# A change to a kernel

A Trainium2 kernel in raw Bass. Each change is traced through the code before it is run; then its result is given, and at the end why.

## The inputs

From the reference program:

~~~python
D_MODEL = 1024
BATCH = 1
SEQ = 1024
DEPTH = 2
DEC_BATCH = 1
DEC_SEQ = 64
PAST_LEN = 1024
CHUNK = 64
D_MIX = D_MODEL
A_WIDTH = D_MIX // 2
A_BLOCKS = 8
A_BLOCK_W = A_WIDTH // A_BLOCKS
CONV_W = 4
LRU_C = 8.0
B_HEAD_DIM = 64
B_WIDTH = D_MIX // 4
B_HEADS = B_WIDTH // B_HEAD_DIM
IDX_HEADS = 8
IDX_DIM = 32
TOPK_MAX = 256
C_HALF = 32
C_HEAD_DIM = 2 * C_HALF
C_WIDTH = D_MIX // 4
C_HEADS = C_WIDTH // C_HEAD_DIM
Q_BLOCK = 128
EPS = 1e-6
IN_SIZES = (A_WIDTH, A_WIDTH, B_WIDTH, B_WIDTH, B_WIDTH, B_WIDTH, IDX_HEADS * IDX_DIM, IDX_DIM, IDX_HEADS,
            C_WIDTH, C_WIDTH, C_WIDTH, C_WIDTH)
D_IN = sum(IN_SIZES)
kernel_name = 'hybrid_rglru_dsa_diffattn_stream_step'
~~~

The reference program's inputs, by name, type and shape:

~~~text
x_prompt: float32 [1, 1024, 1024]
x_sample: float32 [1, 64, 1024]
cache_a_conv: float32 [2, 1, 3, 512]
state_a_h: float32 [2, 1, 512]
cache_b_k: float32 [2, 1, 1024, 4, 64]
cache_b_v: float32 [2, 1, 1024, 4, 64]
cache_b_kidx: float32 [2, 1, 1024, 32]
cache_c_k: float32 [2, 1, 1024, 4, 64]
cache_c_v: float32 [2, 1, 1024, 4, 64]
norm_pre: float32 [2, 1024]
norm_post: float32 [2, 1024]
w_in: float32 [2, 1024, 3368]
w_out: float32 [2, 1024, 1024]
a_conv_w: float32 [2, 4, 512]
a_conv_b: float32 [2, 512]
a_rg_w: float32 [2, 8, 64, 64]
a_rg_b: float32 [2, 512]
a_in_w: float32 [2, 8, 64, 64]
a_in_b: float32 [2, 512]
a_lambda: float32 [2, 512]
c_lam_q1: float32 [2, 32]
c_lam_k1: float32 [2, 32]
c_lam_q2: float32 [2, 32]
c_lam_k2: float32 [2, 32]
c_subln: float32 [2, 64]
~~~

## The kernel

This version passes the check below. Parts that the changes do not touch are left out, as marked.

~~~python
import concourse.bass as bass
from concourse import mybir
from contextlib import ExitStack
DEPTH = 2
P = 128
DM = 1024
KT = DM // P
NPR, NSA = 1024, 64
N = NPR + NSA
NT = 9
SAMPLE = NT - 1
PAST = 1024
AW = 512
AJ = AW // P
TAPS = 4
AXW = (TAPS - 1) + NPR + (TAPS - 1) + NSA
ACW = AXW - (TAPS - 1)
AS0 = NPR + TAPS - 1
HB, DB = 4, 64
HC, DC = 4, 64
CHALF = 32
HI, DI = 8, 32
TOPK = 256
EPS = 1e-6
LRU_C = 8.0
BW = 256
UW = 256
BANK = 512
LOWEST = -3.4028234663852886e38
MASKED = -1e30
UNITS = ["iq", "ik", "ax0", "ax1", "ag0", "ag1", "ck", "cq", "bk", "bq", "bv", "bg", "cv", "cg"]
RING = 2
C_CONVW, C_CONVB, C_RB, C_IB, C_LAM, C_BUF, C_H0 = 0, 16, 20, 24, 28, 32, 44
C_GPRE, C_INIT, C_LAMV, C_SUB = 48, 56, 58, 58 + 4 * CHALF
C_N = C_SUB + DC
def rows(t):
    return P if t < SAMPLE else NSA
def width(t):
    return P * (t + 1) if t < SAMPLE else PAST + NSA
def pieces(w):
    return [(c, min(BANK, w - c)) for c in range(0, w, BANK)]
def even_pieces(w):
    n = -(-w // BANK)
    assert w % (2 * n) == 0 or w == PAST + NSA
    return [(c, BANK * i, min(-(-w // n) + -(-w // n) % 2, w - c)) for i, c in
            enumerate(range(0, w, -(-w // n) + -(-w // n) % 2))]
SCORED = [t for t in range(NT) if width(t) > TOPK]
# ... lines 48 to 51 left out
SCW = _at
IXW = SCW // 2 + N
ORDER = [2, SAMPLE, 3, 0, 1, 4, 5, 6, 7]
BITS = 31
SPLITS = [8, 8, BITS - 16]
FIRST_PROJ = 3
BACKLOG = 4
YTR = 2
def schedule():
    units = [(t, kind, h) for t in ORDER for kind in "CB" for h in range(4)]
    steps = []
    per = 8
    waiting = []
    finish = []
    def qk(i):
        return [("qk", i, m) for m in range(2 if units[i][1] == "C" else 1)]
    def some_proj():
        if not waiting:
            return []
        n, q = waiting.pop(0)
        return [("proj", n, q)] + ([("square", n)] if q == 3 else [])
    steps += qk(0)
    for i, (t, kind, h) in enumerate(units):
        nk = -(-width(t) // P)
        groups = [("tr", i, g) for g in range(-(-nk // 4))]
        nxt = qk(i + 1) if i + 1 < len(units) else []
        fill = []
        if i >= per * (ORDER.index(SAMPLE) + 1) + FIRST_PROJ and (kind == "C" or len(waiting) > BACKLOG):
            fill = some_proj()
        steps += nxt[:1]
        pv = [("pv", i - 1)] if i else []
        if len(groups) == 1:
            steps += pv
        if finish:
            steps.append(("rows", finish.pop(0)))
        steps += nxt[1:] + fill + groups[:1]
        if fill and fill[-1][0] == "square":
            finish.append(fill[-1][1])
        if len(groups) > 1:
            steps += pv
        steps += groups[1:]
        if i % per == YTR and i >= per:
# ... lines 94 to 106 left out
ATT, STEPS = schedule()
SLOTJOBS = [("xt", t) for t in range(NT)] + [("fm", "iq", 0), ("fm", "iq", 1), ("fm", "ik", 0), ("iwt",), ("iw",)]
# ... lines 109 to 117 left out
TMG = [(0, 4), (4, 8), (8, 9)]
SLOTJOBS += [("tm", u, g) for u in UNITS[10:] for g in range(len(TMG))]
SLOTJOBS += [s for s in STEPS if s[0] == "qk"]
SLOT = {k: n for n, k in enumerate(SLOTJOBS)}
UNIT_END = {u: ("fm", u, 1) for u in UNITS[:10]} | {u: ("tm", u, 2) for u in UNITS[10:]} | {"ik": ("iwt",)}
MAPS = [s for s in STEPS if s[0] == "qk"]
TJOB = {k: n for n, k in enumerate([s for s in STEPS if s[0] in ("tr", "ytr")])}
def groups_of(i):
    return -(-(-(-width(ATT[i][0]) // P)) // 4)
def build(nc, x0, w_in, acst, gate_w, npost, w_out, ckT, kidxT, vcache,
          y, o_k, o_ik, o_v, o_conv, o_h):
    f32, bf16, i32, u16 = mybir.dt.float32, mybir.dt.bfloat16, mybir.dt.int32, mybir.dt.uint16
    ALU = mybir.AluOpType
    ACT = mybir.ActivationFunctionType
    X = mybir.AxisListType.X
    ctx = ExitStack()
    with ctx:
        f32r = mybir.dt.float32r
        room = [nc.sbuf_base]
        def region(name, cols):
            at = (room[0] + 31) // 32 * 32
            room[0] = at + 4 * cols
            return nc.alloc_sbuf_tensor_at(name, [P, cols], f32, offset=at), at
        def rounded(name, cols, at):
            return nc.alloc_sbuf_tensor_at(name, [P, cols], f32r, offset=at)
        def sb(name, cols, dt=f32):
            at = (room[0] + 31) // 32 * 32
            room[0] = at + cols * (2 if dt == bf16 else 4)
            return nc.alloc_sbuf_tensor_at(name, [P, cols], dt, offset=at)
# ... lines 147 to 151 left out
        r_ix, at_ix = region("r_ix", IXW)
        r_sc, at_sc = region("r_sc", SCW)
# ... lines 154 to 158 left out
        ident = sb("ident", P)
        diagm = sb("diagm", P, bf16)
        chunk = sb("chunk", P, bf16)
# ... lines 162 to 165 left out
        sm = sb("sm", 256)
        smi = sb("smi", 32, i32)
        xnT = r_xn[:, :].rearrange("p (k n) -> p k n", k=KT)
        kTc = r_xn[:, 0:4 * PAST].rearrange("p (c n) -> p c n", c=4)
        vc = r_xn[:, 4 * PAST:8 * PAST].rearrange("p (k n) -> p k n", k=8)
        wo = r_xn[:, 0:KT * DM].rearrange("p (k n) -> p k n", k=KT)
        qk = r_qk[:, :].rearrange("p (c n) -> p c n", c=8)
        QK0 = {"ck": 0, "cq": 2, "bk": 4, "bq": 6}
# ... lines 174 to 188 left out
        ikc = r_sc[:, SCW - PAST:SCW]
        iwT = r_sc[0:HI, SCW - PAST - N:SCW - PAST]
        iqs = [rounded("iqs%d" % b, HI * P, at_vg + 4 * (2 * N + b * HI * P)) for b in range(2)]
        iqp = [rounded("iq_" + b, 2 * N, at_vg + 4 * (2 * N + 2 * HI * P + n * 2 * N)) for n, b in enumerate(("hi", "lo"))]
        iq3 = [a[:, :].rearrange("p (c n) -> p c n", c=2) for a in iqp]
        iqs4 = [a[:, :].rearrange("p (g c n) -> p g c n", g=4, c=2) for a in iqs]
        qpc = r_ix[:, SCW // 2:SCW // 2 + 8 * P].rearrange("p (h m c n) -> p h m c n", h=2, m=2, c=2)
        qpb = r_sc[:, 4 * N:4 * N + 4 * P].rearrange("p (h c n) -> p h c n", h=2, c=2)
        ixh = r_ix[:, :].bitcast(bf16)
        unsel = {t: ixh[:, SC0[t]:SC0[t] + width(t)] for t in SCORED}
        eqs = ixh[:, SCW:SCW + N]
        eqn = r_ix[:, :].bitcast(u16)[:, SCW + N:SCW + 2 * N]
        sc = {t: r_sc[:, SC0[t]:SC0[t] + width(t)] for t in SCORED}
        ex = [r_sc[:, b * N:(b + 1) * N] for b in range(4)]
# ... lines 203 to 215 left out
        sp4, nsp8 = sm[:, 124:128], sm[:, 220:224]
        spt = sm[:, 128:144].rearrange("p (a j) -> p a j", a=4)
        lams = sm[:, 144:148]
        nlam = sm[:, 148:149]
        negm = sm[:, 152:156]
        den = sm[:, 156:160]
        rden = sm[:, 160:164]
        mixc = sm[:, 164:166]
        msc, rsc = sm[:, 168:172], sm[:, 172:176]
        sso, rso = sm[:, 176:178], sm[:, 178:180]
        hl = sm[:, 184:192].rearrange("p (j g) -> p j g", j=AJ)
        cvl = sm[:, 192:216].rearrange("p (j g c) -> p j g c", j=AJ, g=2)
        lamp = sm[:, 216:217]
# ... lines 229 to 232 left out
        ps = ctx.enter_context(nc.psum_tensor("ps", [P, 8 * BANK], f32))
        slot_ap = [ps[:, 0:3 * BANK], ps[:, 3 * BANK:6 * BANK]]
        tbank = ps[:, 6 * BANK:7 * BANK]
        obank = ps[:, 7 * BANK:7 * BANK + DC]
        mixb = ps[:, 2 * BANK:4 * BANK].rearrange("p (s b) -> p s b", s=2)
        SEMS = []
        def sem(name):
            s = ctx.enter_context(nc.semaphore(name))
            SEMS.append(s)
            return s
# ... lines 243 to 253 left out
        pads = sem("pads")
        conv_done, cvl_done = sem("conv_done"), sem("cvl_done")
        sp_e, sp_ready = sem("sp_e"), sem("sp_ready")
        dve_step, pool_step = sem("dve_step"), sem("pool_step")
        tanh_ready, ez_ready, ez1_ready = sem("tanh_ready"), sem("ez_ready"), sem("ez1_ready")
        ikf_ready, high_ready, kc_high, kc_low = sem("ikf_ready"), sem("high_ready"), sem("kc_high"), sem("kc_low")
        qc_ready, qb_ready, qp_zero = sem("qc_ready"), sem("qb_ready"), sem("qp_zero")
        decay_done, gx_done = sem("decay_done"), sem("gx_done")
        m2_ready, root_ready = sem("m2_ready"), sem("root_ready")
        u_ready, h_ready, ya_ready = sem("u_ready"), sem("h_ready"), sem("ya_ready")
        hl_ready = sem("hl_ready")
        sel_ready = sem("sel_ready")
        lam_s, lam_e, lam_ready = sem("lam_s"), sem("lam_e"), sem("lam_ready")
# ... lines 267 to 273 left out
        setup = ctx.enter_context(nc.semaphore("setup"))
        copied = [ctx.enter_context(nc.semaphore("copied%d" % t)) for t in range(NT)]
        with nc.Block() as block:
            @block.sync
            def _(sp):
                for t in range(NT):
                    sp.dma_start(y[P * t:P * t + rows(t), :], x0[P * t:P * t + rows(t), :]).then_inc(copied[t], 16)
            @block.vector
            def _(dve):
                dve.wait_ge(setup, 4)
                idr = r_xn[:, 0:P]
                nc.vector.tensor_copy(idr, ident[:, :]).then_inc(setup, 1)
                dve.wait_ge(setup, 5)
                fold = r_xn[:, P:P + DI]
# ... lines 288 to 298 left out
            @block.gpsimd
            def _(pool):
                nc.gpsimd.memset(ident[:, :], 0.0).then_inc(setup, 1)
                nc.gpsimd.memset(diagm[:, :], 0.0).then_inc(setup, 1)
                nc.gpsimd.memset(mhalf[:, :], -0.5)
                nc.gpsimd.memset(chunk[:, :], 0.0).then_inc(setup, 1)
                pool.wait_ge(setup, 3)
                nc.gpsimd.memset(chunk[0:64, 64:128], 1.0)
                nc.gpsimd.affine_select(out=ident[:, :], in_=ident[:, :], compare_op=ALU.not_equal, fill=1.0,
                                        base=0, pattern=[[-1, P]], channel_multiplier=1).then_inc(setup, 1)
                nc.gpsimd.affine_select(out=diagm[:, :], in_=diagm[:, :], compare_op=ALU.not_equal, fill=MASKED,
                                        base=0, pattern=[[-1, P]], channel_multiplier=1)
        def on_slot(key, w=3 * BANK, r=P):
            slot = slot_ap[SLOT[key] % 2][0:r, :]
            if key[0] == "qk" and ATT[key[1]][0] != SAMPLE and SLOT[key] % 2:
                slot = slot[:, BANK:]
            return slot[:, 0:min(w, slot.shape[1])]
        def wait_filled(eng, key):
            n = SLOT[key]
            eng.wait_ge(filled[n % 2], n // 2 + 1)
        def wait_drained(eng, key):
            n = SLOT[key]
            eng.wait_ge(drained[n % 2], n // 2 + 1)
        def drains(ins, key):
            return ins.then_inc(drained[SLOT[key] % 2], 1)
        def tokens_ready(eng):
            wait_drained(eng, ("tm", UNITS[-1], 1))
            wait_drained(eng, ("tm", UNITS[-1], 2))
        def sample_v(kt, kind, h):
            col = {"B": 0, "C": 2}[kind] * BW + DB * h
            if kt < PAST // P:
                return vc[:, kt, (0 if kind == "B" else BW) + DB * h:(0 if kind == "B" else BW) + DB * (h + 1)], P
            return vg[0:NSA, SAMPLE, col:col + DB], NSA
        def evac_pT(eng, copy, i, g):
            t = ATT[i][0]
            r, w = rows(t), width(t)
            eng.wait_ge(t_filled, TJOB[("tr", i, g)] + 1)
            if i >= 2 and g == 0:
                eng.wait_ge(o_filled, i - 1)
# ... lines 338 to 345 left out
        def combine(dve, link, i, f):
            t, kind, h = ATT[i]
            r, w = rows(t), width(t)
            vec = nc.vector
            maps = 2 if kind == "C" else 1
            for m in range(maps):
                wait_drained(dve, ("qk", i, m))
            d = [den[0:r, (f + m) % 4:(f + m) % 4 + 1] for m in range(2)]
            rr = [rden[0:r, 2 * (i % 2) + m:2 * (i % 2) + m + 1] for m in range(2)]
            if kind == "B":
                vec.reciprocal(rr[0], d[0]).then_inc(comb_ready, 1)
                return
            vec.reciprocal(rr[0], d[0])
            link(vec.reciprocal(rr[1], d[1]))
            cf = mixc[0:r, i % 2:i % 2 + 1]
            link(vec.tensor_scalar(cf, d[0], rr[1], nlam[0:r, :], ALU.mult, ALU.mult))
            e0, e1 = ex[2 * (i % 2)][0:r, 0:w], ex[2 * (i % 2) + 1][0:r, 0:w]
            vec.scalar_tensor_tensor(e0, e1, cf, e0, ALU.mult, ALU.add).then_inc(comb_ready, 1)
        def divide(dve, i, link):
            t, kind, h = ATT[i]
            n, r = i // 8, rows(t)
            vec = nc.vector
            dve.wait_ge(o_filled, i + 1)
            if n >= 2 and kind == "C" and h == 0:
                dve.wait_ge(t_filled, TJOB[("ytr", n - 2)] + 1)
            if kind == "C" and h == 0 and n >= 1:
                dve.wait_ge(y_ready, 2 * n - 1)
            col = (BW if kind == "C" else 0) + DC * h
            yy = yt[n % 2][0:r, col:col + DC]
            vec.tensor_scalar(yy, obank[0:r, :], rden[0:r, 2 * (i % 2):2 * (i % 2) + 1], None,
                              ALU.mult).then_inc(o_drained, 1)
            dve.wait_ge(o_drained, i + 1)
            if kind == "C":
                vec.scalar_tensor_tensor(ysq[0:r, :], yy, 1.0 / DC, yy, ALU.mult, ALU.mult,
                                         accum_out=msc[0:r, h:h + 1]).then_inc(yh_ready, 1)
        with nc.Fori(0, DEPTH) as layer:
            with nc.Block() as block:
                @block.sync
                def _(sp):
                    def load_x(t):
                        r0 = P * t
                        if t >= 2:
                            sp.wait_ge(xs_ready, t - 1)
                        sp.wait_ge(copied[t], 16)
                        sp.dma_start(xt[t % 2][0:rows(t), :], y[r0:r0 + rows(t), :]).then_inc(x_in[t % 2], 16)
                    def load_unit(u):
                        if u >= RING:
                            wait_filled(sp, UNIT_END[UNITS[u - RING]])
                        sp.dma_start(ring[u % RING], w_in[layer, u]).then_inc(w_ready[u % RING], 16)
# ... lines 395 to 414 left out
                    wait_filled(sp, UNIT_END[UNITS[-1]])
                    sp.dma_start(kTc, ckT[layer]).then_inc(kc_in, 16)
                    sp.dma_start(vc, vcache[layer]).then_inc(kc_in, 16)
                    sp.wait_ge(cvl_done, 1)
                    sp.dma_start(o_conv[layer], sm[:, 192:216]).then_inc(stored, 16)
                    sp.wait_ge(hl_ready, 1)
                    sp.dma_start(o_h[layer], sm[:, 184:192]).then_inc(stored, 16)
                    wait_drained(sp, ("fm", "bk", 0))
                    wait_drained(sp, ("fm", "bk", 1))
                    sp.dma_start(o_k[layer, :, 0:2, :], qk[:, 4:6, :]).then_inc(stored, 16)
                    sp.dma_start(o_k[layer, :, 2:4, :], qk[:, 0:2, :]).then_inc(stored, 16)
                    tokens_ready(sp)
                    for n, c in enumerate((0, 2)):
                        sp.dma_start(o_v[layer, n, 0:NPR].rearrange("(t p) n -> p t n", p=P),
                                     vg[:, 0:SAMPLE, c * BW:(c + 1) * BW]).then_inc(stored, 16)
                        sp.dma_start(o_v[layer, n, NPR:N], vg[0:NSA, SAMPLE, c * BW:(c + 1) * BW]).then_inc(stored, 16)
                    last = max(i for i, (t, _, _) in enumerate(ATT) if t == SAMPLE)
                    def finish(n):
                        t = ORDER[n]
                        r, r0 = rows(t), P * t
                        if n >= 1:
                            sp.wait_ge(res_ready, n)
                        sp.dma_start(xres[0:r, :], y[r0:r0 + r, :]).then_inc(xres_in, 16)
                    def store(n):
                        t = ORDER[n]
                        r, r0 = rows(t), P * t
                        sp.wait_ge(res_ready, n + 1)
                        sp.dma_start(y[r0:r0 + r, :], res[0:r, :]).then_inc(y_stored, 16)
                    finish(0)
                    sp.wait_ge(o_filled, last + 1)
                    sp.dma_start(wo, w_out[layer]).then_inc(wo_in, 16)
                    for n in range(NT):
# ... lines 447 to 453 left out
                def _(pool):
                    steps = [0]
                    def link(ins):
                        steps[0] += 1
                        ins.then_inc(pool_step, 1)
                        pool.wait_ge(pool_step, steps[0])
                    nc.gpsimd.memset(r_res[:, :], 0.0).then_inc(wg_zero, 1)
                    for t in range(NT):
                        r = rows(t)
                        pool.wait_ge(ss_ready, t + 1)
                        link(nc.gpsimd.tensor_scalar(rsx[0:r, t:t + 1], ssx[0:r, t:t + 1], 1.0 / DM, EPS,
                                                     ALU.mult, ALU.add))
                        nc.gpsimd.tensor_tensor(rsx[0:r, t:t + 1], rsx[0:r, t:t + 1], mhalf[0:r, 0:1],
                                                ALU.pow).then_inc(rs_ready, 1)
                    pool.wait_ge(cst_in, 16)
                    link(nc.gpsimd.tensor_scalar(sub2[:, :], cst[:, C_SUB:C_SUB + DC],
                                                 cst[:, C_INIT + 1:C_INIT + 2], None, ALU.mult))
                    wait_drained(pool, ("fm", "ax1", 0))
                    wait_drained(pool, ("fm", "ax1", 1))
                    for j in range(AJ):
                        nc.gpsimd.tensor_copy(cvl[:, j, 0, :], ax[j][:, NPR:NPR + 3])
                        ins = nc.gpsimd.tensor_copy(cvl[:, j, 1, :], ax[j][:, AXW - 3:AXW])
                    ins.then_inc(cvl_done, 1)
                    for j in range(AJ):
                        wait_drained(pool, ("ga", j, 1))
                        nc.gpsimd.tensor_tensor(ac[j], ac[j], tw[2 * (j % 2) + 1], ALU.mult).then_inc(gx_done, 1)
                        q = ax[j][:, 0:ACW]
                        pool.wait_ge(tanh_ready, j + 1)
                        nc.gpsimd.tensor_scalar(q, q, 1.0, None, ALU.add).then_inc(ez1_ready, 1)
                        pool.wait_ge(ez1_ready, j + 1)
                        nc.gpsimd.tensor_tensor(q, q, tw[2 * (j % 2)], ALU.mult).then_inc(decay_done, 1)
                    pool.wait_ge(gx_done, AJ)
                    pool.wait_ge(root_ready, 1)
                    for j in range(AJ):
                        nc.gpsimd.tensor_tensor(ac[j], ac[j], tw[j], ALU.mult).then_inc(u_ready, 1)
                    for j in range(AJ):
                        pool.wait_ge(h_ready, 2 * j + 2)
                        if j == 0:
                            wait_drained(pool, ("fm", "ag1", 0))
                            wait_drained(pool, ("fm", "ag1", 1))
                        nc.gpsimd.tensor_tensor(ag[:, j, 0:NPR], ag[:, j, 0:NPR], tw[j][:, 0:NPR], ALU.mult)
                        nc.gpsimd.tensor_tensor(ag[:, j, NPR:N], ag[:, j, NPR:N], tw[j][:, AS0:ACW],
                                                ALU.mult).then_inc(ya_ready, 1)
                    pool.wait_ge(sel_ready, len(SCORED))
                    nc.gpsimd.memset(qpc, 0.0)
                    nc.gpsimd.memset(qpb, 0.0).then_inc(qp_zero, 1)
                    pool.wait_ge(qp_zero, 1)
                    for key in (("fm", "cq", 0), ("fm", "cq", 1), ("fm", "bq", 0), ("fm", "bq", 1)):
                        wait_drained(pool, key)
                    def pad_c(n):
                        t, r = ORDER[n], rows(ORDER[n])
                        if n:
                            wait_filled(pool, ("qk", 8 * n - 5, 1))
                        for g in range(4):
                            rg = slice(CHALF * g, CHALF * (g + 1))
                            ins = nc.gpsimd.tensor_copy(qpc[rg, g // 2, g % 2, :, 0:r],
                                                        qk[rg, QK0["cq"]:QK0["cq"] + 2, P * t:P * t + r])
                            if g < 3:
                                link(ins)
                        ins.then_inc(qc_ready, 1)
                        pool.wait_ge(qc_ready, n + 1)
                    def pad_b(n):
                        t, r = ORDER[n], rows(ORDER[n])
                        if n:
                            wait_filled(pool, ("qk", 8 * n - 1, 0))
                        for g in range(2):
                            rg = slice(DB * g, DB * (g + 1))
                            ins = nc.gpsimd.tensor_copy(qpb[rg, g, :, 0:r],
                                                        qk[rg, QK0["bq"]:QK0["bq"] + 2, P * t:P * t + r])
                            if g < 1:
                                link(ins)
                        ins.then_inc(qb_ready, 1)
                        pool.wait_ge(qb_ready, n + 1)
                    pad_c(0)
                    pad_b(0)
                    for s in STEPS:
                        if s[0] == "qk" and s[2] == 0:
                            if s[1] % 8 == 4 and s[1] // 8 + 1 < NT:
                                pad_c(s[1] // 8 + 1)
                            if s[1] % 8 == 0 and s[1]:
                                pad_b(s[1] // 8)
                        if s[0] == "pv":
                            t, kind, h = ATT[s[1]]
                            if h < 3:
                                continue
                            n, r = s[1] // 8, rows(t)
                            yy = yt[n % 2]
                            pool.wait_ge(o_drained, s[1] + 1)
                            if kind == "C":
                                pool.wait_ge(yh_ready, HC * (n + 1))
                                link(nc.gpsimd.tensor_scalar(rsc[0:r, :], msc[0:r, :], EPS, None, ALU.add))
                                link(nc.gpsimd.tensor_tensor(rsc[0:r, :], rsc[0:r, :], mhalf[0:r, :], ALU.pow))
# ... lines 546 to 557 left out
                        elif s[0] == "square":
                            n = s[1]
                            r = rows(ORDER[n])
                            b = n % 2
                            pool.wait_ge(sso_ready, n + 1)
                            link(nc.gpsimd.tensor_scalar(rso[0:r, b:b + 1], sso[0:r, b:b + 1], 1.0 / DM, EPS,
                                                         ALU.mult, ALU.add))
                            nc.gpsimd.tensor_tensor(rso[0:r, b:b + 1], rso[0:r, b:b + 1], mhalf[0:r, 0:1],
                                                    ALU.pow).then_inc(rso_ready, 1)
                        elif s[0] == "rows":
                            n = s[1]
                            r = rows(ORDER[n])
                            pool.wait_ge(mix_drained, n + 1)
                            pool.wait_ge(xres_in, 16 * (n + 1))
                            nc.gpsimd.tensor_tensor(res[0:r, :], res[0:r, :], xres[0:r, :], ALU.add)\
                              .then_inc(res_ready, 1)
                @block.scalar
                def _(act):
# ... lines 576 to 583 left out
                    act.wait_ge(lam_s, 2)
                    nc.scalar.activation(lams[:, 2:4], lams[:, 0:2], ACT.Exp).then_inc(lam_e, 1)
                    act.wait_ge(sp_e, 1)
                    nc.scalar.activation(spt[:, 1, :], spt[:, 0, :], ACT.Exp, scale=-1.0).then_inc(sp_e, 1)
                    def evac_fm(u, s):
                        key = ("fm", u, s)
# ... lines 590 to 622 left out
                    def stack_out(t, half):
                        key = ("iqs", t, half)
                        r = rows(t)
                        wait_filled(act, key)
                        if t in SCORED[2:] and half == 0:
                            wait_filled(act, ("ix", SCORED[SCORED.index(t) - 2], HI - 1))
                        src = on_slot(key).rearrange("p (g n) -> p g n", g=3)[:, 0:2, 0:2 * r]\
                            .rearrange("p g (c n) -> p g c n", c=2)
                        drains(nc.scalar.activation(iqs4[SCORED.index(t) % 2][:, 2 * half:2 * half + 2, :, 0:r], src,
                                                    ACT.Copy), key)
# ... lines 633 to 660 left out
                    for j in range(AJ):
# ... lines 662 to 674 left out
                        act.wait_ge(conv_done, j + 1)
                        nc.scalar.activation(ax[j][:, 0:ACW], tw[b], ACT.Exp, scale=nsp8[:, j:j + 1]).then_inc(ez_ready, 1)
                        act.wait_ge(ez_ready, j + 1)
                        nc.scalar.activation(tw[b], tw[b], ACT.Tanh, scale=sp4[:, j:j + 1]).then_inc(tanh_ready, 1)
# ... lines 679 to 686 left out
                    for u in UNITS[10:]:
                        for g, (t0, t1) in enumerate(TMG):
# ... lines 689 to 697 left out
                            drains(nc.scalar.activation(vg[0:r, t0:t1, c:c + BW], src, fn), key)
                    act.wait_ge(sel_ready, len(SCORED))
                    nmap = 0
                    for s in STEPS:
                        if s[0] == "qk":
                            i, m = s[1], s[2]
                            t = ATT[i][0]
                            r, w = rows(t), width(t)
                            c = nmap % 4
                            act.wait_ge(negm_ready, nmap + 1)
                            if i >= 2:
                                last = TJOB[("tr", i - 2, groups_of(i - 2) - 1)]
                                act.wait_ge(t_filled, last + 1)
                            ins = nc.scalar.activation(ex[2 * (i % 2) + m][0:r, 0:w], on_slot(s, w, r), ACT.Exp,
                                                       bias=negm[0:r, c:c + 1], accum_out=den[0:r, c:c + 1])
                            drains(ins, s)
                            nmap += 1
                        elif s[0] == "tr" and ATT[s[1]][1] == "C":
                            i, g = s[1], s[2]
                            evac_pT(act, nc.scalar.copy, i, g)
                        elif s[0] == "ytr":
                            n = s[1]
                            t = ORDER[n]
                            r = rows(t)
                            act.wait_ge(t_filled, TJOB[s] + 1)
                            src = tbank.rearrange("p (c n) -> p c n", c=4)[:, :, 0:r]
                            nc.scalar.activation(yTb[:, :, P * t:P * t + r], src, ACT.Copy).then_inc(t_drained, 1)
# ... lines 725 to 735 left out
                def _(dve):
                    steps = [0]
                    def link(ins):
                        steps[0] += 1
                        ins.then_inc(dve_step, 1)
                        dve.wait_ge(dve_step, steps[0])
                    vec = nc.vector
                    dve.wait_ge(cst_in, 16)
# ... lines 744 to 751 left out
                    def scale_x(t):
                        r = rows(t)
                        dve.wait_ge(rs_ready, t + 1)
                        if t >= 2:
                            n = SLOT[("xt", t - 2)]
                            dve.wait_ge(filled[n % 2], n // 2 + 1)
                        vec.tensor_scalar(xs[t % 2][0:r, :], xt[t % 2][0:r, :], rsx[0:r, t:t + 1], None,
                                          ALU.mult).then_inc(xs_ready, 1)
# ... lines 760 to 783 left out
                    vec.tensor_scalar(nsp8, acc, -LRU_C, None, ALU.mult)
                    vec.tensor_scalar(sp4, acc, LRU_C / 2, None, ALU.mult).then_inc(sp_ready, 1)
                    half = slice(64, P)
                    dve.wait_ge(ikc_in, 64)
# ... lines 788 to 825 left out
                    def count(bound, last_inc):
                        for c, t in enumerate(SCORED):
                            b = bound if isinstance(bound, float) else bound[0:rows(t), c:c + 1]
                            ins = vec.tensor_scalar(unsel[t][0:rows(t), :], sc[t][0:rows(t), :], b, None,
                                                    ALU.is_ge, ALU.add, accum_out=cnt[0:rows(t), c:c + 1])
                        return ins
# ... lines 832 to 947 left out
                def _(pe):
                    def wait_free(key):
                        n = SLOT[key]
                        if n >= 2:
                            pe.wait_ge(drained[n % 2], n // 2)
                    def fills(ins, key):
                        ins.then_inc(filled[SLOT[key] % 2], 1)
# ... lines 955 to 963 left out
                    def unit_in(u):
                        n = UNITS.index(u)
                        pe.wait_ge(w_ready[n % RING], 16 * (n // RING + 1))
                        return ring[n % RING]
                    def channels(u, s):
                        key = ("fm", u, s)
                        w = unit_in(u)
                        wait_free(key)
                        for c0, cn in pieces(N):
                            for k in range(KT):
                                ins = nc.tensor.matmul(on_slot(key)[:, c0:c0 + cn], w[:, k, P * s:P * (s + 1)],
                                                       xnT[:, k, c0:c0 + cn], start=(k == 0), stop=(k == KT - 1))
                        fills(ins, key)
# ... lines 977 to 994 left out
                    def stack(t, half):
                        key = ("iqs", t, half)
                        r = rows(t)
                        wait_free(key)
                        for g in (2 * half, 2 * half + 1):
                            rg = slice(DI * g, DI * (g + 1))
                            b0 = BANK * (g % 2)
                            for n, m in enumerate((selh, sell)):
                                ins = nc.tensor.matmul(on_slot(key)[:, b0:b0 + 2 * r], m[rg, :],
                                                       iq3[n][rg, :, P * t:P * t + r], start=(n == 0), stop=(n == 1))
                        fills(ins, key)
                    pe.wait_ge(setup, 14)
                    for key in (("fm", "iq", 0), ("fm", "iq", 1), ("fm", "ik", 0)):
                        wait_drained(pe, key)
                    pe.wait_ge(kc_low, 1)
                    for t in SCORED:
                        r, w = rows(t), width(t)
                        if t == SCORED[0]:
                            stack(t, 0)
                            stack(t, 1)
                        wait_drained(pe, ("iqs", t, 0))
                        wait_drained(pe, ("iqs", t, 1))
                        for h in range(HI):
                            key = ("ix", t, h)
# ... lines 1019 to 1036 left out
                    for u in UNITS[2:6]:
                        channels(u, 0)
                        channels(u, 1)
                    pe.wait_ge(wg_in, 32)
                    for j in range(AJ):
                        pe.wait_ge(conv_done, j + 1)
                        for g in range(2):
                            key = ("ga", j, g)
# ... lines 1045 to 1061 left out
                                        xnT[:, k, P * t:P * t + rows(t)], w[:, k, :], start=(k == 0), stop=(k == KT - 1))
                            fills(ins, key)
                    tokens_ready(pe)
                    nqk = 0
                    seen_sample = False
                    for s in STEPS:
                        if s[0] == "qk":
                            i, m = s[1], s[2]
                            t, kind, h = ATT[i]
                            r, w = rows(t), width(t)
                            if t == SAMPLE and not seen_sample:
                                pe.wait_ge(kc_in, 32)
                                seen_sample = True
                            wait_free(s)
                            if kind == "C":
                                q, kk = qpc[:, h % 2, m, h // 2, 0:r], QK0["ck"] + h // 2
                            else:
                                q, kk = qpb[:, h % 2, h // 2, 0:r], QK0["bk"] + h // 2
                            if h == 0 and m == 0:
                                pe.wait_ge(qc_ready if kind == "C" else qb_ready, i // 8 + 1)
                            cc = (2 if kind == "C" else 0) + h // 2
                            masked = unsel.get(t) if kind == "B" else None
                            if masked is not None:
                                pe.wait_ge(sel_ready, SCORED.index(t) + 1)
                            parts = pieces(w)
                            if t < SAMPLE and masked is None:
                                parts = pieces(w - P) + [(w - P, P)]
                            for c0, cn in parts:
                                if t < SAMPLE:
                                    keys = qk[:, kk, c0:c0 + cn]
                                elif c0 < PAST:
                                    keys = kTc[:, cc, c0:c0 + cn]
                                else:
                                    keys = qk[:, kk, NPR:N]
                                out = on_slot(s)[0:r, c0:c0 + cn]
                                diag = t < SAMPLE and c0 + cn == w and masked is None
                                ins = nc.tensor.matmul(out, q, keys,
                                                       start=True, stop=not (diag or masked is not None))
                                if masked is not None:
                                    ins = nc.tensor.matmul(out, diagm[:, 0:r], masked[:, c0:c0 + cn],
                                                           start=False, stop=True)
                                elif diag:
                                    ins = nc.tensor.matmul(out, diagm[:, :], chunk[:, :], start=False, stop=True)
                            fills(ins, s)
                        elif s[0] == "tr":
                            i, g = s[1], s[2]
                            t = ATT[i][0]
                            r, w = rows(t), width(t)
                            n = TJOB[s]
                            if n:
                                pe.wait_ge(t_drained, n)
                            if g == 0:
                                pe.wait_ge(comb_ready, i + 1)
                            for k in range(4 * g, min(4 * g + 4, -(-w // P))):
                                kn = min(P, w - P * k)
                                ins = nc.tensor.transpose(tbank[0:kn, P * (k - 4 * g):P * (k - 4 * g) + r],
                                                          ex[2 * (i % 2)][0:r, P * k:P * k + kn], ident[0:r, 0:r])
                            ins.then_inc(t_filled, 1)
                        elif s[0] == "pv":
                            i = s[1]
                            t, kind, h = ATT[i]
                            r, w = rows(t), width(t)
                            pe.wait_ge(t_drained, TJOB[("tr", i, groups_of(i) - 1)] + 1)
                            if i:
                                pe.wait_ge(o_drained, i)
                            nk = -(-w // P)
                            for k in range(nk):
# ... lines 1129 to 1136 left out
                        elif s[0] == "ytr":
                            n = s[1]
                            t = ORDER[n]
                            r = rows(t)
                            pe.wait_ge(t_drained, TJOB[s])
                            pe.wait_ge(y_ready, 2 * n + 2)
                            for c in range(4):
                                ins = nc.tensor.transpose(tbank[:, P * c:P * c + r],
                                                          yt[n % 2][0:r, P * c:P * (c + 1)], ident[0:r, 0:r])
                            ins.then_inc(t_filled, 1)
                        elif s[0] == "proj":
# ... lines 1148 to 1150 left out
                            if part == 0:
                                if n:
                                    pe.wait_ge(mix_drained, n)
                                else:
                                    last = 8 * ORDER.index(SAMPLE) + 7
                                    wait_drained(pe, ("qk", last, 0))
                                    wait_drained(pe, ("qk", last - 1, 0))
                                pe.wait_ge(t_drained, TJOB[("ytr", n)] + 1)
                            if n == 0 and part == 0:
                                pe.wait_ge(wo_in, 16)
                                pe.wait_ge(ya_ready, AJ)
                            c0, k0 = BANK * (part // 2), KT // 2 * (part % 2)
                            for k in range(k0, k0 + KT // 2):
# ... lines 1164 to 1172 left out
def kernel(x_prompt, x_sample, cache_a_conv, state_a_h, cache_b_k, cache_b_v, cache_b_kidx, cache_c_k, cache_c_v,
# ... lines 1174 to 1179 left out
    L = DEPTH
# ... lines 1181 to 1188 left out
    def cols(name):
        a, n = col[name]
        return w[..., a:a + n]
    units = []
# ... lines 1193 to 1199 left out
    def channels(a, n):
        return np.asarray(a).reshape(L, n, AJ, P).transpose(0, 3, 1, 2)
# ... lines 1202 to 1213 left out
    def heads_first(a):
        return np.asarray(a).reshape(L, PAST, 2, P).transpose(0, 3, 2, 1)
# ... lines 1216 to 1231 left out
    args = [nc.dram_tensor(n, a.shape, mybir.dt.float32, kind="ExternalInput").ap() for n, a in arrays.items()]
    args += [nc.dram_tensor(n, s, mybir.dt.float32, kind="ExternalOutput").ap() for n, s in outs.items()]
# ... lines 1234 to 1242 left out
    def group(g):
        s = slice(0, NPR) if g == 0 else slice(NPR, N)
        return [c(o_conv[g]), c(o_h[g]), c(o_k[0][:, None, s]), c(o_v[0][:, None, s]), c(o_ik[:, None, s]),
                c(o_k[1][:, None, s]), c(o_v[1][:, None, s])]
    return tuple([c(y[None, 0:NPR]), c(y[None, NPR:N])] + group(0) + group(1))
~~~

## The check

Each version is built for the chip and then run in the instruction-level simulator with its race detector on. The run must end, and the outputs must be finite and agree with the reference within bounds. A version can fail by a data race, a semaphore race, a deadlock, NaN or inf, wrong values, a read of memory that it has not written, or a refusal by the build. The simulator fills memory that was never written with NaN and refuses most reads of bytes that still belong to an earlier tile. The race detector takes semaphore waits and drains, with what follows from them, as order. Queue order serves between TensorE's matmuls and transposes, except in the row-tile case below; on another engine it does not order a compute instruction's write after an earlier compute instruction's read, whatever the distance. It also counts as data races, when nothing orders them, two engines on one PSUM bank and 32-partition quadrant, reads included; two matmuls from different row tiles of one tiling mode into one bank and quadrant; and two Pool instructions in which different Q7 cores both read or both write the same 16 partitions, the cores being counted from each operand's start partition. A wait on an engine's compute instruction covers its earlier compute instructions. Most reads of SBUF or PSUM bytes last written under another tensor's name are refused, padding included.

## Change 1, to the kernel above

~~~diff
--- before.py
+++ after.py
@@ -64,7 +64,9 @@
     waiting = []
     finish = []
     def qk(i):
-        return [("qk", i, m) for m in range(2 if units[i][1] == "C" else 1)]
+        if units[i][1] == "C":
+            return [("qk", i, 0), ("qk", i, 1)]
+        return [("qk", i, 0), ("qk", i + 1, 0)] if units[i][2] % 2 == 0 else []
     def some_proj():
         if not waiting:
             return []
@@ -78,13 +80,13 @@
         fill = []
         if i >= per * (ORDER.index(SAMPLE) + 1) + FIRST_PROJ and (kind == "C" or len(waiting) > BACKLOG):
             fill = some_proj()
-        steps += nxt[:1]
+        steps += nxt
         pv = [("pv", i - 1)] if i else []
         if len(groups) == 1:
             steps += pv
         if finish:
             steps.append(("rows", finish.pop(0)))
-        steps += nxt[1:] + fill + groups[:1]
+        steps += fill + groups[:1]
         if fill and fill[-1][0] == "square":
             finish.append(fill[-1][1])
         if len(groups) > 1:
@@ -122,6 +124,7 @@
 UNIT_END = {u: ("fm", u, 1) for u in UNITS[:10]} | {u: ("tm", u, 2) for u in UNITS[10:]} | {"ik": ("iwt",)}
 MAPS = [s for s in STEPS if s[0] == "qk"]
 TJOB = {k: n for n, k in enumerate([s for s in STEPS if s[0] in ("tr", "ytr")])}
+PAIR = {MAPS[n]: MAPS[n:n + 2] for n in range(0, len(MAPS), 2)}
 def groups_of(i):
     return -(-(-(-width(ATT[i][0]) // P)) // 4)
 def build(nc, x0, w_in, acst, gate_w, npost, w_out, ckT, kidxT, vcache,
@@ -192,8 +195,6 @@
         iqp = [rounded("iq_" + b, 2 * N, at_vg + 4 * (2 * N + 2 * HI * P + n * 2 * N)) for n, b in enumerate(("hi", "lo"))]
         iq3 = [a[:, :].rearrange("p (c n) -> p c n", c=2) for a in iqp]
         iqs4 = [a[:, :].rearrange("p (g c n) -> p g c n", g=4, c=2) for a in iqs]
-        qpc = r_ix[:, SCW // 2:SCW // 2 + 8 * P].rearrange("p (h m c n) -> p h m c n", h=2, m=2, c=2)
-        qpb = r_sc[:, 4 * N:4 * N + 4 * P].rearrange("p (h c n) -> p h c n", h=2, c=2)
         ixh = r_ix[:, :].bitcast(bf16)
         unsel = {t: ixh[:, SC0[t]:SC0[t] + width(t)] for t in SCORED}
         eqs = ixh[:, SCW:SCW + N]
@@ -219,7 +220,7 @@
         nlam = sm[:, 148:149]
         negm = sm[:, 152:156]
         den = sm[:, 156:160]
-        rden = sm[:, 160:164]
+        rden = sm[:, 224:232]
         mixc = sm[:, 164:166]
         msc, rsc = sm[:, 168:172], sm[:, 172:176]
         sso, rso = sm[:, 176:178], sm[:, 178:180]
@@ -257,7 +258,6 @@
         dve_step, pool_step = sem("dve_step"), sem("pool_step")
         tanh_ready, ez_ready, ez1_ready = sem("tanh_ready"), sem("ez_ready"), sem("ez1_ready")
         ikf_ready, high_ready, kc_high, kc_low = sem("ikf_ready"), sem("high_ready"), sem("kc_high"), sem("kc_low")
-        qc_ready, qb_ready, qp_zero = sem("qc_ready"), sem("qb_ready"), sem("qp_zero")
         decay_done, gx_done = sem("decay_done"), sem("gx_done")
         m2_ready, root_ready = sem("m2_ready"), sem("root_ready")
         u_ready, h_ready, ya_ready = sem("u_ready"), sem("h_ready"), sem("ya_ready")
@@ -351,7 +351,7 @@
             for m in range(maps):
                 wait_drained(dve, ("qk", i, m))
             d = [den[0:r, (f + m) % 4:(f + m) % 4 + 1] for m in range(2)]
-            rr = [rden[0:r, 2 * (i % 2) + m:2 * (i % 2) + m + 1] for m in range(2)]
+            rr = [rden[0:r, 2 * (i % 4) + m:2 * (i % 4) + m + 1] for m in range(2)]
             if kind == "B":
                 vec.reciprocal(rr[0], d[0]).then_inc(comb_ready, 1)
                 return
@@ -372,7 +372,7 @@
                 dve.wait_ge(y_ready, 2 * n - 1)
             col = (BW if kind == "C" else 0) + DC * h
             yy = yt[n % 2][0:r, col:col + DC]
-            vec.tensor_scalar(yy, obank[0:r, :], rden[0:r, 2 * (i % 2):2 * (i % 2) + 1], None,
+            vec.tensor_scalar(yy, obank[0:r, :], rden[0:r, 2 * (i % 4):2 * (i % 4) + 1], None,
                               ALU.mult).then_inc(o_drained, 1)
             dve.wait_ge(o_drained, i + 1)
             if kind == "C":
@@ -494,44 +494,7 @@
                         nc.gpsimd.tensor_tensor(ag[:, j, 0:NPR], ag[:, j, 0:NPR], tw[j][:, 0:NPR], ALU.mult)
                         nc.gpsimd.tensor_tensor(ag[:, j, NPR:N], ag[:, j, NPR:N], tw[j][:, AS0:ACW],
                                                 ALU.mult).then_inc(ya_ready, 1)
-                    pool.wait_ge(sel_ready, len(SCORED))
-                    nc.gpsimd.memset(qpc, 0.0)
-                    nc.gpsimd.memset(qpb, 0.0).then_inc(qp_zero, 1)
-                    pool.wait_ge(qp_zero, 1)
-                    for key in (("fm", "cq", 0), ("fm", "cq", 1), ("fm", "bq", 0), ("fm", "bq", 1)):
-                        wait_drained(pool, key)
-                    def pad_c(n):
-                        t, r = ORDER[n], rows(ORDER[n])
-                        if n:
-                            wait_filled(pool, ("qk", 8 * n - 5, 1))
-                        for g in range(4):
-                            rg = slice(CHALF * g, CHALF * (g + 1))
-                            ins = nc.gpsimd.tensor_copy(qpc[rg, g // 2, g % 2, :, 0:r],
-                                                        qk[rg, QK0["cq"]:QK0["cq"] + 2, P * t:P * t + r])
-                            if g < 3:
-                                link(ins)
-                        ins.then_inc(qc_ready, 1)
-                        pool.wait_ge(qc_ready, n + 1)
-                    def pad_b(n):
-                        t, r = ORDER[n], rows(ORDER[n])
-                        if n:
-                            wait_filled(pool, ("qk", 8 * n - 1, 0))
-                        for g in range(2):
-                            rg = slice(DB * g, DB * (g + 1))
-                            ins = nc.gpsimd.tensor_copy(qpb[rg, g, :, 0:r],
-                                                        qk[rg, QK0["bq"]:QK0["bq"] + 2, P * t:P * t + r])
-                            if g < 1:
-                                link(ins)
-                        ins.then_inc(qb_ready, 1)
-                        pool.wait_ge(qb_ready, n + 1)
-                    pad_c(0)
-                    pad_b(0)
                     for s in STEPS:
-                        if s[0] == "qk" and s[2] == 0:
-                            if s[1] % 8 == 4 and s[1] // 8 + 1 < NT:
-                                pad_c(s[1] // 8 + 1)
-                            if s[1] % 8 == 0 and s[1]:
-                                pad_b(s[1] // 8)
                         if s[0] == "pv":
                             t, kind, h = ATT[s[1]]
                             if h < 3:
@@ -1065,44 +1028,49 @@
                     nqk = 0
                     seen_sample = False
                     for s in STEPS:
-                        if s[0] == "qk":
-                            i, m = s[1], s[2]
-                            t, kind, h = ATT[i]
+                        if s[0] == "qk" and s in PAIR:
+                            t, kind, _ = ATT[s[1]]
                             r, w = rows(t), width(t)
                             if t == SAMPLE and not seen_sample:
                                 pe.wait_ge(kc_in, 32)
                                 seen_sample = True
-                            wait_free(s)
-                            if kind == "C":
-                                q, kk = qpc[:, h % 2, m, h // 2, 0:r], QK0["ck"] + h // 2
-                            else:
-                                q, kk = qpb[:, h % 2, h // 2, 0:r], QK0["bk"] + h // 2
-                            if h == 0 and m == 0:
-                                pe.wait_ge(qc_ready if kind == "C" else qb_ready, i // 8 + 1)
-                            cc = (2 if kind == "C" else 0) + h // 2
+                            for key in PAIR[s]:
+                                wait_free(key)
                             masked = unsel.get(t) if kind == "B" else None
                             if masked is not None:
                                 pe.wait_ge(sel_ready, SCORED.index(t) + 1)
                             parts = pieces(w)
                             if t < SAMPLE and masked is None:
                                 parts = pieces(w - P) + [(w - P, P)]
+                            kd = CHALF if kind == "C" else DB
+                            last = {}
                             for c0, cn in parts:
-                                if t < SAMPLE:
-                                    keys = qk[:, kk, c0:c0 + cn]
-                                elif c0 < PAST:
-                                    keys = kTc[:, cc, c0:c0 + cn]
-                                else:
-                                    keys = qk[:, kk, NPR:N]
-                                out = on_slot(s)[0:r, c0:c0 + cn]
-                                diag = t < SAMPLE and c0 + cn == w and masked is None
-                                ins = nc.tensor.matmul(out, q, keys,
-                                                       start=True, stop=not (diag or masked is not None))
-                                if masked is not None:
-                                    ins = nc.tensor.matmul(out, diagm[:, 0:r], masked[:, c0:c0 + cn],
-                                                           start=False, stop=True)
-                                elif diag:
-                                    ins = nc.tensor.matmul(out, diagm[:, :], chunk[:, :], start=False, stop=True)
-                            fills(ins, s)
+                                for key in PAIR[s]:
+                                    h, m = ATT[key[1]][2], key[2]
+                                    g = 2 * (h % 2) + m if kind == "C" else h % 2
+                                    rg = slice(kd * g, kd * (g + 1))
+                                    qq, kk = (QK0["cq"], QK0["ck"]) if kind == "C" else (QK0["bq"], QK0["bk"])
+                                    cc = (2 if kind == "C" else 0) + h // 2
+                                    if t < SAMPLE:
+                                        keys = qk[rg, kk + h // 2, c0:c0 + cn]
+                                    elif c0 < PAST:
+                                        keys = kTc[rg, cc, c0:c0 + cn]
+                                    else:
+                                        keys = qk[rg, kk + h // 2, NPR:N]
+                                    diag = t < SAMPLE and c0 + cn == w and masked is None
+                                    last[key] = nc.tensor.matmul(on_slot(key)[0:r, c0:c0 + cn],
+                                                                 qk[rg, qq + h // 2, P * t:P * t + r], keys,
+                                                                 start=True, stop=not (diag or masked is not None))
+                            for c0, cn in parts:
+                                for key in PAIR[s]:
+                                    out = on_slot(key)[0:r, c0:c0 + cn]
+                                    if masked is not None:
+                                        last[key] = nc.tensor.matmul(out, diagm[:, 0:r], masked[:, c0:c0 + cn],
+                                                                     start=False, stop=True)
+                                    elif t < SAMPLE and c0 + cn == w:
+                                        last[key] = nc.tensor.matmul(out, diagm[:, :], chunk[:, :], start=False, stop=True)
+                            for key in PAIR[s]:
+                                fills(last[key], key)
                         elif s[0] == "tr":
                             i, g = s[1], s[2]
                             t = ATT[i][0]
~~~

### Trace

Step 1, the hunks in order.
- `qk(i)` in `schedule`: a C unit gives two maps. A B unit with even h gives its own map and that of i+1, and an odd h gives none.
- Step order: `steps += nxt` puts all of the next unit's maps before `pv` and `tr`.
- `PAIR`: consecutive entries of `MAPS`, two by two.
- `qpc` and `qpb` views removed from r_ix and r_sc.
- `rden` moves from sm 160:164 to 224:232.
- Semaphores `qc_ready`, `qb_ready` and `qp_zero` removed.
- `combine` and `divide` index `rden` by i % 4.
- Pool: the memsets, `pad_c`, `pad_b` and their waits removed.
- PE: a pair of maps is issued together from 32-row (C) or 64-row (B) slices of `qk`. The mask matmuls come afterwards, then two `fills`.

Step 2, pairing. `MAPS` begins (0,0),(0,1),(1,0),(1,1)...(3,0),(3,1),(4,0),(5,0),(6,0),(7,0),(8,0)... Every emission has two entries, so the pairs from `range(0, len(MAPS), 2)` fit the emissions. The two slots are consecutive numbers, hence of opposite parity. The last emission is at unit 69, qk 70 and 71; units 70 and 71 emit nothing more. `ATT[key[1]]` agrees in t and kind within a pair. The pairing is consistent.

Step 3, PSUM banks under row tiles. Do two row tiles meet in one bank? One key uses banks 0-2, the other 3-5 (4-5 for a non-sample odd slot). For C with h=0 the keys take rows 0-31 and 32-63 into different banks. Within one key the row tile is constant. The next pair may use other row tiles in the same banks, but `for key in PAIR[s]: wait_free(key)` makes PE wait for the exp that drained each slot. The diagonal and mask matmuls have 128 rows, a different tiling mode from the 32- or 64-row ones, and the check's row-tile clause names tiles of one mode. Nothing here collides.

Step 4, accumulate bits. For t=7, kind C, the parts are (0,512), (512,384), (896,128). The last two share a bank, and the `start=True` at 896 clears the bits of that bank only after the 384-column part is complete. Its bits at 896 are then set, and `diagm` x `chunk` adds onto it. In the masked case each piece has its own bank: w=1088 gives 512, 512, 64. The later mask matmul finds set bits. Sums stay right.

Step 5, operands. Contracting 32 rows of group g equals the old zero-padded product. Starts 0, 32, 64, 96 and 0, 64 are row-tile positions, and stationary and moving operands share `rg`. The moved read of `qk` for cq and bq: the old Pool waits on those drains are gone. PE's `wait_free` for the tm jobs runs through later counts of both drained semaphores, and `tokens_ready(pe)` follows, so earlier slots are covered. Legal and ordered.

Step 6, `rden`. Columns 224:232 lie inside sm's 256, above nsp8 at 220:224. Whether a left-out line uses 224 up cannot be seen. i % 4 gives a unit four units of life, more than before.

Step 7, the ACT stream with the new order. The exp of map (i, m) waits, for i >= 2, on `last = TJOB[("tr", i - 2, groups_of(i - 2) - 1)]` through `act.wait_ge(t_filled, last + 1)`. Previously qk(i) was emitted at unit i-1, after every tr(i-2). Now an odd B map i is emitted at unit i-2, ahead of tr(i-2). Does the transpose depend on ACT itself? Take units 3, 11 and 5 by hand.

Step 8, unit 3 (t=2, C, h=3). Width is 384, nk=3, one group. The steps are qk 4, qk 5, pv 2, tr(3,0). ACT does exp 4 (tr 2 filled) and then stops at exp 5 for tr(3,0). PE has issued qk 4 and 5, once the unit 3 maps drained. pv 2 needs tr(2,0) drained, which ACT did one unit earlier. tr(3,0) needs `t_drained` up to its own number, met, and `comb_ready` 4, which comes from DVE after the unit 3 exps. PE fills it and ACT resumes. A single group passes.

Step 9, unit 5 (B, h=1). It emits qk 6 and 7. ACT stops at exp 7 for tr(5,0). Only `ATT[s[1]][1] == "C"` transposes are evacuated by ACT, so B ones drain elsewhere, presumably on DVE, whose loop is left out. One group passes here in any case.

Step 10, unit 11 (SAMPLE, C, h=3). `ORDER[1]` is SAMPLE, so units 8-11 are C. Width is 1088, nk=9, and the groups are 3. Unit 12 is B with h=0, so `nxt` is qk 12 and qk 13. The steps are qk(12,0), qk(13,0), tr(11,0), pv 10, tr(11,1), tr(11,2). `fill` starts only at i >= 19.
- ACT: exp 12 needs tr(10,2) filled, which precedes. Exp 13 waits for `t_filled` >= TJOB[("tr", 11, 2)] + 1. ACT reaches its evacuation of tr(11,0) only after that.
- PE: it issues both maps, then tr(11,0) with its `t_filled` increment. At tr(11,1), n = TJOB[tr(11,1)], and `if n: pe.wait_ge(t_drained, n)` needs tr(11,0) drained.
- tr(11,0) is a C job, drained by `evac_pT(act, nc.scalar.copy, i, g)` in ACT's stream, behind exp 13.
So ACT waits for tr(11,2), PE waits for the drain of tr(11,0), and ACT owns that drain. This is a cycle.

Step 11, can another increment open it? `t_drained` counts jobs in order: n earlier evacuations are required and only n-1 precede. The other sources are the B copies and ytr, which belong to other job numbers; ytr is also on ACT. The body of evac_pT is partly left out, but the call on ACT and PE's wait are printed. PE also cannot skip: pv 10 comes after tr(11,0) and does not drain it. The cycle holds whatever the timing.

Step 12, remaining places. Pool's removed waits release nobody, since no remaining printed line names the removed semaphores. `last` and `last - 1` in proj name qk 15 and 14, which exist. The mask wait on `sel_ready` stays. The `den` columns: map n+4 overwrites only after the t_filled wait, which implies the earlier combine.

Step 13, weighing. No race, build refusal or wrong value is found before unit 11 of the first layer. The forecast is a hang there: ACT at the exp of unit 13 and PE at the second transpose group of unit 11, on every schedule.

Verdict before the run: it deadlocks (chance of passing: 4 in 100).

### Result

The version deadlocked.

~~~text
DeadlockException: Deadlock detected!
simulate(): machine quiescent with 17 timeline(s) still parked — deadlock:
  Core 0: PE waits for ACT, ACT waits for PE.
  The program has branches, so an instruction said to be still to come may never run.
  Core 0: PE is stuck at I-4694 (Matmult, kernel.py:1085): t_drained (Sem105) is 18 and must be >= 19. ACT I-1039 (TensorCopy, kernel.py:342) adds 1 on each pass of its loop, and ACT is stuck in that loop at I-1124; 128 more instructions would add to it.
  Core 0: ACT is stuck at I-1124 (Activation, kernel.py:674): t_filled (Sem104) is 19 and must be >= 21. PE I-4456 (Matmult, kernel.py:1085) adds 1 on each pass of its loop, and PE is stuck in that loop at I-4694; 128 more instr
~~~

## Trying a fix

Step 10 found this cycle. TJOB numbers unit 11's transposes 18, 19, 20: PE at tr(11,1) needs `t_drained` 19 and has 18; ACT at exp 13 needs `t_filled` 21 and has 19. ACT's second B exp must again follow tr(11,2).

~~~diff
--- before.py
+++ after.py
@@ -65,7 +65,5 @@
     finish = []
     def qk(i):
-        if units[i][1] == "C":
-            return [("qk", i, 0), ("qk", i, 1)]
-        return [("qk", i, 0), ("qk", i + 1, 0)] if units[i][2] % 2 == 0 else []
+        return [("qk", i, m) for m in range(2 if units[i][1] == "C" else 1)]
     def some_proj():
         if not waiting:
~~~

`MAPS` keeps its order, so `PAIR` still makes PE issue both maps at the first key and ignore the second. ACT now meets exp 13 in unit 12, after evacuating unit 11. Before each pair, both older exps stand in earlier units, so `wait_free` closes no new cycle. The left-out DVE loop again sees nearly its old order. What remains is a hidden fault, such as a left-out user of sm 224:232 or a row-tile race. Chance of passing: 84 in 100.

The patched version passed the check.

The run confirms that the cycle is gone and that the paired row-tile matmuls pass the check; the patched version was not run on a chip. The patch cures the fault. It gives up the early step of each odd B map, so exp 13 again follows `tr(11,2)`. Exp 13 has to run after `tr(11,2)`, since it writes `ex[2 * (i % 2) + m]`, unit 11's input; in ACT's stream its step has to stand only behind the evacuation of `tr(11,1)`. The forecast's DVE order is a guess at left-out lines.

## Why change 1 failed

A wait cannot be met when the increment that it needs depends on a later step of the waiting engine itself: here ACT's evacuation of `tr(11,0)` stands behind exp 13. The code's two waits decide it: ACT's `act.wait_ge(t_filled, last + 1)` and PE's `pe.wait_ge(t_drained, n)`. Before the change map i stood in unit i-1, after every group of i-2. A chip would hang too (not run): the Trainium skill's page "Debugging Trainium Hangs" lists unsatisfiable semaphore waits as a cause.

The trace in hindsight. The forecast before the run was right, and steps 10 and 11 decided it and hold. Step 9's drain of B transposes on DVE is a guess from left-out lines, and step 6 leaves columns 224:232 open. The patched version keeps the paired row-tile matmuls and the moved `rden` and passes, so the claim of step 3 and the open point of step 6 are settled for the check only.

To carry over. When a step list shared by several engines is reordered so that a job is issued earlier, recompute every wait whose target was fixed relative to the old position, and look for a target that needs a later step of the waiting engine itself. Trace a unit with several transpose groups, since a unit with one group hides the cycle.
